# A change to a kernel

A Trainium2 kernel in raw Bass. Each change is traced through the code before it is run; then its result is given, and at the end why.

## The inputs

From the reference program:

~~~python
D_MODEL = 1024
BATCH = 1
SEQ = 512
DEPTH = 2
CHUNK = 64
N_MIXERS = 2
N_A = (DEPTH + 1) // 2
N_B = DEPTH // 2
FOX_HEADS = 16
FOX_HEAD_DIM = D_MODEL // FOX_HEADS
Q_BLOCK = 128
RNN_WIDTH = (4 * D_MODEL // 3) // 128 * 128
RNN_BLOCKS = 16
RNN_BLOCK_W = RNN_WIDTH // RNN_BLOCKS
CONV_WIDTH = 4
RG_C = 8.0
D_FF = (8 * D_MODEL // 3 + 255) // 256 * 256
RMS_EPS = 1e-6
kernel_name = "fox_rglru_macaron_hybrid"
_drawn_inputs = setup_inputs
def setup_inputs(seed: int = 0) -> dict:
    key = jax.random.key(seed)
    ks = jax.random.split(key, 24)
    D, R = D_MODEL, RNN_WIDTH
    a0 = jax.random.uniform(ks[20], (N_B, R), jnp.float32, 0.9, 0.999)
    s0 = a0 ** (1.0 / RG_C)
    return {
        "x": jax.random.normal(ks[0], (BATCH, SEQ, D), jnp.float32),
        "ffn1_norm": _gain(ks[1], (DEPTH, D)),
        "ffn1_w_gu": _normal(ks[2], (DEPTH, D, 2 * D_FF), D),
        "ffn1_w_down": _normal(ks[3], (DEPTH, D_FF, D), D_FF),
        "mix_norm": _gain(ks[4], (DEPTH, D)),
        "ffn2_norm": _gain(ks[5], (DEPTH, D)),
        "ffn2_w_gu": _normal(ks[6], (DEPTH, D, 2 * D_FF), D),
        "ffn2_w_down": _normal(ks[7], (DEPTH, D_FF, D), D_FF),
        "fox_w_in": _normal(ks[8], (N_A, D, 3 * D + FOX_HEADS), D),
        "fox_b_f": 2.0 + 0.5 * jax.random.normal(ks[9], (N_A, FOX_HEADS), jnp.float32),
        "fox_w_out": _normal(ks[10], (N_A, D, D), D),
        "lru_w_in": _normal(ks[11], (N_B, D, 2 * R), D),
        "lru_conv_w": _normal(ks[12], (N_B, CONV_WIDTH, R), CONV_WIDTH),
        "lru_conv_b": 0.02 * jax.random.normal(ks[13], (N_B, R), jnp.float32),
        "lru_w_a": _normal(ks[14], (N_B, RNN_BLOCKS, RNN_BLOCK_W, RNN_BLOCK_W), RNN_BLOCK_W),
        "lru_b_a": 0.02 * jax.random.normal(ks[15], (N_B, R), jnp.float32),
        "lru_w_i": _normal(ks[16], (N_B, RNN_BLOCKS, RNN_BLOCK_W, RNN_BLOCK_W), RNN_BLOCK_W),
        "lru_b_i": 0.02 * jax.random.normal(ks[17], (N_B, R), jnp.float32),
        "lru_lambda": jnp.log(s0) - jnp.log1p(-s0),
        "lru_w_out": _normal(ks[18], (N_B, R, D), R),
        "final_norm": _gain(ks[19], (D,)),
    }
def setup_inputs(seed=0):
    import zlib
    import numpy as np
    out = dict(_drawn_inputs(seed))
    spreads = {}
    factors = {'lru_b_a': 34.257, 'lru_b_i': 21.804}
    for name, (base, spread) in spreads.items():
        noise = np.random.default_rng([zlib.crc32(name.encode()), seed]).standard_normal(out[name].shape)
        drawn = base * np.exp(spread * noise) if base else spread * noise
        out[name] = __import__('jax').numpy.asarray(drawn.astype(out[name].dtype))
    for name, factor in factors.items():
        out[name] = (out[name] * factor).astype(out[name].dtype)
    return out
~~~

## The kernel

This version passes the check below. Parts that the changes do not touch are left out, as marked.

~~~python
from contextlib import ExitStack
import numpy as np
import concourse.bass as bass
from concourse import mybir
F32 = mybir.dt.float32
F32R = mybir.dt.float32r
ALU = mybir.AluOpType
ACT = mybir.ActivationFunctionType
AX = mybir.AxisListType
ts = bass.ts
P = 128
T = 512
D = 1024
DEPTH = 2
HEADS = 16
HEAD_DIM = D // HEADS
R = (4 * D // 3) // 128 * 128
LRU_BLOCKS = 16
LRU_BLOCK = R // LRU_BLOCKS
TAPS = 4
RG_C = 8.0
D_FF = (8 * D // 3 + 255) // 256 * 256
EPS = 1e-6
KD = D // P
KF = D_FF // P
KR = R // P
TT = T // P
HALF_F = KF // 2
N_FFN = 2 * DEPTH
N_NORMS = 3 * DEPTH + 1
MASKED = -1e30
GATE_HALF = 5
BAND = [[i for i in range(KR)
# ... lines 34 to 36 left out
GATE_BLOCKS = sum(len(BAND[m]) for m in range(GATE_HALF))
COL_GAIN = 0
COL_CONV_W = COL_GAIN + N_NORMS * KD
COL_CONV_B = COL_CONV_W + TAPS * KR
COL_B_A = COL_CONV_B + KR
COL_B_I = COL_B_A + KR
COL_LAMBDA = COL_B_I + KR
COL_B_F = COL_LAMBDA + KR
N_PARAMS = COL_B_F + 1
PAIR = 2 * KD * P
DOWN = HALF_F * P
STREAM = [
# ... lines 49 to 57 left out
BASE, COLS, UNIT_COLS = {}, {}, []
for _kind, _n, _cols in STREAM:
    BASE[_kind], COLS[_kind] = len(UNIT_COLS), _cols
    UNIT_COLS += [_cols] * _n
N_UNITS = len(UNIT_COLS)
# ... lines 63 to 67 left out
GATE_UNITS = [BASE["gates_low"] + i for i in range(2)] + [BASE["gates_high"] + i for i in range(2)]
BRANCH_UNITS = [BASE["gate_br_first"]] + [BASE["gate_br_rest"] + j for j in range(KR // 2 - 1)]
FREED = {"gu0": 0, "qk": KF, "gu1": KF + KD, "gu2": 2 * KF + KD, "gu3": 3 * KF + KD}
def build_trunk(nc, x_t, params, gu, down, qk, f_w, v_w, fox_out, rec, gates, gate_br, lru_out, out_t):
    ctx = ExitStack()
    with ctx:
        base = (nc.sbuf_base + 31) // 32 * 32
        nc_room = nc.sbuf_bytes_remaining
        ctx.enter_context(nc.sbuf_tensor("slab", [P, (nc.sbuf_bytes_remaining - 64) // 4], F32))
        end = [0]
        def place(at, name, cols, dt=F32, parts=P):
            return nc.alloc_sbuf_tensor_at(name, [parts, cols], dt, offset=base + 4 * at)
        def area(cols):
            at = end[0]
            end[0] = at + (cols + 7) // 8 * 8
            return at
        def sb(name, cols, dt=F32, parts=P):
            return place(area(cols), name, cols, dt, parts)
        def sem(name):
            return ctx.enter_context(nc.semaphore(name))
# ... lines 88 to 92 left out
        r_bc = sb("r_bc", T)
# ... lines 94 to 118 left out
        q_raw = place(h_area, "q_raw", KD * T)
        k_raw = place(h_area + KD * T, "k_raw", KD * T)
        o_hi = place(h_area, "o_hi", KD * T, F32R)
        o_lo = place(h_area + KD * T, "o_lo", KD * T, F32R)
        at = 2 * KD * T
        v_raw = place(h_area + at, "v_raw", TT * D)
        at += TT * D
        forget = [place(h_area + at + i * 2 * T, f"forget{i}", 2 * T, F32R) for i in range(2)]
        at += 4 * T
        QK_COLS, V_COLS, BLOCK_COLS = 6 * T, 2 * TT * P, P * TT * (TT + 1) // 2
# ... lines 129 to 135 left out
        qk_split = [place(qk_at[i], f"qk_split{i}", QK_COLS, F32R) for i in range(2)]
        v_hi = [place(v_at[i], f"v_hi{i}", V_COLS, F32R) for i in range(2)]
        v_lo = [place(v_at[i] + V_COLS, f"v_lo{i}", V_COLS, F32R) for i in range(2)]
        pt_at = xg_area + QK_COLS + 2 * V_COLS
        PT_COLS = (2 + TT) * 2 * P
# ... lines 141 to 143 left out
        f_pack = place(t_area, "f_pack", 2 * T, F32R, 32 + HEADS)
# ... lines 145 to 154 left out
        ps = [ctx.enter_context(nc.psum_tensor(f"ps{b}", [P, T], F32)) for b in range(8)]
        BANK_DOWN, BANK_SSQ, BANK_TOK, BANK_F = 4, 6, 7, 5
        BANK_PT, BANK_O, BANK_GATE, BANK_V = 4, 6, 4, 4
# ... lines 158 to 184 left out
        f_packed = sem("f_packed")
        rows_in = [sem(f"rows_in{i}") for i in range(2)]
        v_raw_done = sem("v_raw_done")
        pads = sem("pads")
        qk_hi_done = sem("qk_hi_done")
        qk_ready = sem("qk_ready")
        v_hi_done = sem("v_hi_done")
        v_ready = sem("v_ready")
        scores_done = sem("scores_done")
# ... lines 194 to 227 left out
        def gain(n, m):
            return par[:, bass.ds(m + (COL_GAIN + n * KD), 1)]
        def col(base, m):
            return par[:, base + m:base + m + 1]
        def f32(ap):
            return ap.bitcast(F32)
        def rolled(eng, n, body, first=0, last=0, unroll=2):
            for k in range(first):
                body(k, k % unroll)
            turns = (n - first - last) // unroll
            if turns > 0:
                with eng.Fori(0, turns) as i:
                    for s in range(unroll):
                        body(i * unroll + (first + s), (first + s) % unroll)
            for k in range(first + max(turns, 0) * unroll, n):
                body(k, k % unroll)
        def pair_of(h):
            return h // 2
        def v_of_pair(pair):
            return v_raw[:].rearrange("p (t c n) -> p t c n", t=TT, n=HEAD_DIM)[:, :, bass.ds(pair * 2, 2), :]
        def v_view(ap):
            return ap.rearrange("p (t c n) -> p t c n", t=TT, n=HEAD_DIM)[:, :, 0:4:3, :]
        def pt_block(buf, i):
            at_ = (i // 2) * 4 * P
            return buf[:, at_:at_ + (i + 1) * 2 * P].rearrange("p (j n) -> p j n", j=i + 1)[:, :, (i % 2) * P:(i % 2 + 1) * P]
        def ahead(step, h, s, i):
            if not (isinstance(h, int) and h + i // TT >= HEADS):
                step(h + i // TT, s + i // TT, i % TT)
        block = ctx.enter_context(nc.Block())
        @block.sync
        def _(sp_):
            sp_.dma_start(par[:], params).then_inc(par_in, 16)
            for k in range(KD // 2):
                sp_.dma_start(x[:, ts(k, T)], x_t[k]).then_inc(x_tile_in[k], 16)
            def load(dram, base, cols):
                def body(k, s):
                    u = k + base
                    slot = (base + s) % 2
                    if not (isinstance(u, int) and u < 2):
                        sp_.wait_ge(unit_ready, u - 1)
                    sp_.dma_start(w_raw[slot][:, 0:cols],
                                  dram[bass.ds(k, 1)].rearrange("a p n -> (a p) n")).then_inc(raw_in[slot], 16)
                return body
            for kind, n, cols in STREAM:
                dram = {"qk": qk, "f": f_w, "v": v_w, "fox_out": fox_out, "rec": rec, "lru_out": lru_out,
                        "gates_low": gates[0:2], "gates_high": gates[2:4],
                        "gate_br_first": gate_br[0:1], "gate_br_rest": gate_br[1:KR // 2]}.get(kind)
                if dram is None:
                    dram = (gu if kind.startswith("gu") else down)[int(kind[-1])]
                rolled(sp_, n, load(dram, BASE[kind], cols), first=2 if kind == "gu0" else 0)
            for m in range(KD):
                sp_.wait_ge(out_made, m + 1)
                sp_.dma_start(out_t[m], x[:, ts(m, T)]).then_inc(out_in_dram, 16)
            sp_.wait_ge(out_in_dram, 16 * KD)
        @block.gpsimd
        def _(pool):
            pool.memset(eps[:], EPS).then_inc(consts, 1)
            pool.memset(ones[:], 1.0).then_inc(consts, 1)
            pool.memset(ident[:], 1.0).then_inc(consts, 1)
            pool.memset(f32(mask_r[:]), 0.0).then_inc(consts, 1)
            pool.wait_ge(consts, 4)
            pool.affine_select(out=ident[:], in_=ident[:], compare_op=ALU.is_equal, fill=0.0, base=0,
                               pattern=[[-1, P]], channel_multiplier=1).then_inc(consts, 1)
            pool.affine_select(out=mask_r[:], in_=f32(mask_r[:]), compare_op=ALU.is_ge, fill=MASKED, base=0,
                               pattern=[[-1, P]], channel_multiplier=1).then_inc(consts, 1)
            pool.wait_ge(consts, 6)
            pool.tensor_copy(ident_r[:], ident[:]).then_inc(consts, 1)
            pool.sem_inc(pt_ready, 2)
            pool.sem_inc(o_ready, 2)
            n_pads = [0]
            def pad(ap, value):
                if n_pads[0]:
                    pool.wait_ge(pads, n_pads[0])
                pool.memset(f32(ap), value).then_inc(pads, 1)
                n_pads[0] += 1
            def pad_q(i):
                pad(qk_split[i][HEAD_DIM:P, 0:2 * T], 0.0)
                pad(qk_split[i][0:HEAD_DIM, 2 * T:4 * T], 0.0)
            def pad_v(i):
                pad(v_hi[i][:], 0.0)
                pad(v_lo[i][:], 0.0)
            pool.wait_ge(unit_done, BASE["qk"])
            for i in range(2):
                pad(forget[i][:], 0.0)
                pad(forget[i][32:34, 0:T], 1.0)
                pad(forget[i][0:2, T:2 * T], 1.0)
            pad_v(0)
            pool.wait_ge(pads, 8)
            pool.wait_ge(f_packed, 2)
            pad_q(0)
            def rows(h):
                b = h % 2
                if h >= 2:
                    pool.wait_ge(scores_done, (h - 1) * TT)
                for row, cols in ((0, slice(0, T)), (32, slice(T, 2 * T))):
                    pool.dma_start(forget[b][row:row + 2, cols], f_pack[h:h + 33:32, cols]).then_inc(rows_in[b], 16)
            rows(0)
            rows(1)
            pool.wait_ge(unit_done, BASE["fox_out"])
            pad_q(1)
            pad_v(1)
            for h in range(2, HEADS):
                rows(h)
        @block.tensor
        def _(pe):
            def mm3(dst, a_hi, a_lo, b_hi, b_lo, start, stop):
                pe.matmul(dst, a_hi, b_hi, start=start, stop=False)
                pe.matmul(dst, a_hi, b_lo, start=False, stop=False)
                return pe.matmul(dst, a_lo, b_hi, start=False, stop=stop)
            def sum_squares(n):
                pe.wait_ge(ssq_added, KD * (n + 1))
                pe.matmul(ps[BANK_SSQ][:], ones[:], ssq[:], start=True, stop=True).then_inc(ssq_mm, 1)
            def pair_unit(base, pair_base, src_hi, src_lo, bank_free, ready=None, after_first=None):
                def body(j, s):
                    u = j + base
                    slot, bank = (base + s) % 2, 2 * ((pair_base + s) % 2)
                    first = isinstance(j, int) and j == 0
                    pe.wait_ge(unit_ready, u + 1)
                    bank_free(j)
                    for k in range(KD):
                        if first and ready:
                            ready(k)
                        for t in range(2):
                            b = ts(2 * k + t, P)
                            last = mm3(ps[bank + t][:], w_hi[slot][:, b], w_lo[slot][:, b],
                                       src_hi[:, ts(k, T)], src_lo[:, ts(k, T)], k == 0, k == KD - 1)
                    last.then_inc(unit_done, 1)
                    if first and after_first:
                        after_first()
                return body
            def after_two(sem_, before, per_unit):
                def wait(j):
                    if not (isinstance(j, int) and j < 2):
                        pe.wait_ge(sem_, j * per_unit + (before - per_unit))
                return wait
            def xg_wait(n):
                return lambda k: pe.wait_ge(xg_ready, KD * n + k + 1)
            def ffn(f, n):
                gu_k, down_k = f"gu{f}", f"down{f}"
                later = after_two(pair_free, FREED[gu_k], 1)
                def bank_free(j):
                    if f == 1 and isinstance(j, int) and j < 2:
                        pe.wait_ge(x_new, KD * n - KD + KD - 2 + 2 * j)
                    later(j)
                rolled(pe, KF, pair_unit(BASE[gu_k], PAIR_BASE[gu_k], xg_hi, xg_lo, bank_free, xg_wait(n),
                                         lambda: sum_squares(n)), first=2)
                def down_tile(m, s):
# ... lines 375 to 390 left out
            def fox(n):
                def first_stats():
                    sum_squares(n)
                    for tt in range(TT):
                        last = pe.matmul(ps[BANK_TOK][:, tt:tt + 1], ssq[:, ts(tt, P)], ones[:, 0:1],
                                         start=True, stop=True)
                    last.then_inc(tok_mm, 1)
                rolled(pe, KD, pair_unit(BASE["qk"], PAIR_BASE["qk"], xg_hi, xg_lo,
                                         after_two(pair_free, FREED["qk"], 1), xg_wait(n), first_stats), first=2)
                u = BASE["f"]
                pe.wait_ge(unit_ready, u + 1)
# ... lines 402 to 423 left out
                def scores(h, s, i):
# ... lines 425 to 428 left out
                    if i == 0:
                        pe.wait_ge(qk_ready, h + 1)
                        pe.wait_ge(rows_in[s % 2], h * 16 + (32 - 16 * (s % 2)))
                    if isinstance(h, int) and h == 0:
                        pe.wait_ge(v_raw_done, 2 * TT)
# ... lines 434 to 438 left out
                    pe.matmul(ps[i][:, i * P:w], ident_r[:], mask_r[:], start=False, stop=True)\
                        .then_inc(scores_done, 1)
                def transposes(h, s, i):
                    at_ = P * (i * (i + 1) // 2)
                    pe.wait_ge(prob_ready, h * TT + (i + 1))
                    pe.wait_ge(pt_ready, h * TT + (i + 1))
                    for j in range(i + 1):
                        last = pe.transpose(ps[BANK_PT + i % 2][:, ts(j, P)], prob[:, at_ + j * P:at_ + (j + 1) * P],
                                            ident[:])
                    last.then_inc(pt_done, 1)
                def values(h, s, i):
                    vb, even = (s // 2) % 2, s % 2 == 0
                    if even and i == 1:
                        pe.wait_ge(v_ready, pair_of(h) + 1)
                        pe.wait_ge(o_ready, pair_of(h) + 1)
                    pe.wait_ge(pt_ready, h * TT + (i + 3))
                    for j in range(i + 1):
# ... lines 456 to 464 left out
                def attend(h, s):
                    for i in range(TT):
                        ahead(transposes, h, s, i + 1)
                        ahead(scores, h, s, i + 5)
                        if i % 2 == 1:
                            values(h, s, i)
# ... lines 471 to 475 left out
                rolled(pe, KD // 2, pair_unit(BASE["fox_out"], PAIR_BASE["fox_out"], o_hi, o_lo,
                                              after_two(x_new, KD * n, 2),
                                              lambda k: pe.wait_ge(o_ready, k + 3)), first=2)
            def lru(n):
                rolled(pe, KR // 2, pair_unit(BASE["rec"], PAIR_BASE["rec"], xg_hi, xg_lo, after_two(rec_ready, 0, 2),
                                              xg_wait(n), lambda: sum_squares(n)), first=2)
                def gate_tiles(i):
                    u, blk = GATE_UNITS[i], 0
                    pe.wait_ge(unit_ready, u + 1)
                    for m0 in range(GATE_HALF):
# ... lines 486 to 491 left out
                        for t, k in enumerate(BAND[m]):
                            last = mm3(ps[BANK_GATE + g % 4][:], w_hi[u % 2][:, ts(blk, P)], w_lo[u % 2][:, ts(blk, P)],
                                       xc_hi[:, ts(k, T)], xc_lo[:, ts(k, T)], t == 0, t == len(BAND[m]) - 1)
                            blk += 1
                        last.then_inc(unit_done if m0 == GATE_HALF - 1 else gate_mm, 1)
                def branch_free(j):
                    if j < 2:
                        pe.wait_ge(rec_ready, KR - 2 + 2 * j)
                    else:
                        pe.wait_ge(gt_ready, 2 * (j - 1))
                def branch(j):
                    base_ = BRANCH_UNITS[j] - j
                    pair_unit(base_, PAIR_BASE["gate_br_first"], xg_hi, xg_lo, branch_free)(j, j)
# ... lines 505 to 535 left out
        def _(act):
            for k in range(KD // 2, KD):
                act.dma_start(x[:, ts(k, T)], x_t[k]).then_inc(x_tile_in[k], 16)
            def hi_split(u, cols, slot):
                if isinstance(u, int):
                    if u >= N_UNITS:
                        return
                    cols = UNIT_COLS[u]
                act.wait_ge(raw_in[slot], u * 8 + (16 - 8 * slot))
                if not (isinstance(u, int) and u < 2):
                    act.wait_ge(unit_done, u - 1)
                act.activation(w_hi[slot][:, 0:cols], w_raw[slot][:, 0:cols], ACT.Copy).then_inc(hi_done, 1)
            def x_tile(n, m, s):
                c = m + KD * n
                if not (isinstance(c, int) and c < 2):
                    act.wait_ge(ssq_added, c - 1)
                act.wait_ge(x_new, m + (KD * (n - 1) + 1))
                if n < N_NORMS - 1:
                    act.activation(xg_hi[:, ts(m, T)], x[:, ts(m, T)], ACT.Copy, scale=gain(n, m))\
                        .then_inc(xg_hi_done, 1)
                act.activation(sq[:, ts(s, T)], x[:, ts(m, T)], ACT.Square).then_inc(sq_done, 1)
            def root(n):
                act.wait_ge(ssq_mm, n + 1)
                act.activation(r_bc[:], ps[BANK_SSQ][:], ACT.Sqrt, scale=1.0 / D, bias=eps[:]).then_inc(sqrt_done, 1)
            def ffn(f, n):
                gu_k, down_k = f"gu{f}", f"down{f}"
                def gu_unit(j, s):
                    if isinstance(j, int) and j == 0:
                        root(n)
                    hi_split(j + (BASE[gu_k] + 2), PAIR, (BASE[gu_k] + s) % 2)
                    act.wait_ge(g_ready, j + (KF * f + 1))
                    act.activation(g_buf[s][:], g_buf[s][:], ACT.Silu).then_inc(silu_done, 1)
                rolled(act, KF, gu_unit, first=2, last=2)
                def down_tile(m, s):
                    u = m * 2 + (BASE[down_k] + 2)
                    hi_split(u, DOWN, BASE[down_k] % 2)
                    x_tile(n + 1, m, s)
                    hi_split(u + 1, DOWN, (BASE[down_k] + 1) % 2)
                rolled(act, KD, down_tile, last=2)
            def fox(n):
                def qk_unit(j, s):
                    if isinstance(j, int) and j == 0:
                        root(n)
                        act.wait_ge(tok_mm, 1)
                        act.activation(r_tok[:], ps[BANK_TOK][:, 0:TT], ACT.Sqrt, scale=1.0 / D, bias=eps[:])\
                            .then_inc(tok_sqrt, 1)
                    hi_split(j + (BASE["qk"] + 2), PAIR, (BASE["qk"] + s) % 2)
                rolled(act, KD, qk_unit, first=2, last=2)
                hi_split(BASE["f"] + 2, 0, BASE["f"] % 2)
                act.wait_ge(f_step, 2)
                act.activation(fl_b[:], fl_a[:], ACT.Abs).then_inc(f_exp, 1)
                act.wait_ge(f_exp, 1)
                act.activation(fl_b[:], fl_b[:], ACT.Exp, scale=-1.0).then_inc(f_exp, 1)
                act.wait_ge(f_exp, 2)
                act.activation(fl_b[:], fl_b[:], ACT.Ln, scale=1.0, bias=ones[0:HEADS, 0:1]).then_inc(f_exp, 1)
                for i in range(4):
                    u = BASE["v"] + i
                    hi_split(u + 2, 0, u % 2)
                    if i % 2 == 1:
                        c = i // 2
                        act.wait_ge(unit_done, u + 1)
                        act.wait_ge(tok_ready, 1)
                        for tt in range(TT):
                            act.activation(v_raw[:, tt * D + c * T:tt * D + (c + 1) * T], ps[BANK_V * (1 - c) + tt][:],
                                           ACT.Copy, scale=r_tok[:, tt:tt + 1]).then_inc(v_raw_done, 1)
                def q_split(pair, b, e):
                    ro = slice(HEAD_DIM * e, HEAD_DIM * (e + 1))
                    act.activation(qk_split[b][ro, 2 * e * T:(2 * e + 1) * T], q_raw[ro, ts(pair, T)], ACT.Copy,
                                   scale=HEAD_DIM ** -0.5).then_inc(qk_hi_done, 1)
                def k_split(pair, b):
                    act.activation(qk_split[b][:, 4 * T:5 * T], k_raw[:, ts(pair, T)], ACT.Copy).then_inc(qk_hi_done, 1)
                def v_split(pair, b):
                    act.activation(v_view(v_hi[b][:]), v_of_pair(pair), ACT.Copy).then_inc(v_hi_done, 1)
                def exp_block(h, s, i):
                    w, at_ = (i + 1) * P, P * (i * (i + 1) // 2)
                    act.wait_ge(max_done, h * TT + (i + 1))
                    act.activation(prob[:, at_:at_ + w], ps[i][:, 0:w], ACT.Exp, bias=neg_max[:, i:i + 1],
                                   accum_out=row_sum[:, i:i + 1]).then_inc(exp_done, 1)
                def pt_high(h, s, i):
                    w = (i + 1) * P
                    act.wait_ge(pt_done, h * TT + (i + 1))
                    src = ps[BANK_PT + i % 2][:, 0:w].rearrange("p (j n) -> p j n", n=P)
                    act.activation(pt_block(pt_hi, i), src, ACT.Copy).then_inc(pt_hi_done, 1)
                def o_split(pair, b):
                    act.activation(o_hi[:, ts(pair, T)], ps[BANK_O + b][:], ACT.Copy).then_inc(o_hi_done, 1)
                def attend(h, s):
                    nb = (s // 2 + 1) % 2
                    more = not (isinstance(h, int) and h + 2 >= HEADS)
                    for i in range(TT):
                        ahead(exp_block, h, s, i + 3)
                        ahead(pt_high, h, s, i + 1)
                        if more and (s % 2, i) == (0, 0):
                            q_split(pair_of(h) + 1, nb, 0)
                        if more and (s % 2, i) == (0, 2):
                            k_split(pair_of(h) + 1, nb)
                        if (s % 2, i) == (0, 3) and not (isinstance(h, int) and h == 0):
                            o_split(pair_of(h) - 1, nb)
                        if more and (s % 2, i) == (1, 0):
                            q_split(pair_of(h) + 1, nb, 1)
                        if more and (s % 2, i) == (1, 2):
                            v_split(pair_of(h) + 1, nb)
                act.wait_ge(pair_free, FREED["qk"] + KD)
                act.wait_ge(pads, 10)
                q_split(0, 0, 0)
                k_split(0, 0)
# ... lines 641 to 646 left out
                exp_block(0, 0, 2)
                act.wait_ge(pads, 14)
                rolled(act, HEADS, attend, first=2, last=2, unroll=4)
                act.wait_ge(pv_done, HEADS // 2)
                o_split(HEADS // 2 - 1, (HEADS // 2 - 1) % 2)
                def out_unit(j, s):
                    hi_split(j + (BASE["fox_out"] + 2), PAIR, (BASE["fox_out"] + s) % 2)
                    for t in range(2):
                        x_tile(n + 1, j * 2 + t, t)
                rolled(act, KD // 2, out_unit, last=2)
            def lru(n):
                def rec_unit(j, s):
# ... lines 659 to 667 left out
                    for t in range(2):
                        m = j * 2 + t
                        act.wait_ge(conv_step, j * 6 + (5 + t))
                        act.activation(xc_hi[:, ts(m, T)], xc[:, ts(m, T)], ACT.Copy).then_inc(xc_hi_done, 1)
                for j in range(KR // 2):
                    rec_unit(j, j % 2)
# ... lines 674 to 689 left out
                def decay(half):
                    act.wait_ge(gate_out, 2 * GATE_HALF * (half + 1))
                    for m in range(half * GATE_HALF, (half + 1) * GATE_HALF):
                        act.activation(q_lru[:, ts(m, T)], r_gate[:, ts(m, T)], ACT.Tanh, scale=lru_nc[:, m:m + 1])\
                            .then_inc(tanh_done, 1)
                        act.activation(r_gate[:, ts(m, T)], r_gate[:, ts(m, T)], ACT.Exp, scale=lru_c[:, m:m + 1])\
                            .then_inc(a_done, 1)
                        act.wait_ge(a_done, m + 1)
                        if m >= 4:
                            act.wait_ge(q_done, m - 3)
                        act.activation(a2[m % 4][:], r_gate[:, ts(m, T)], ACT.Square).then_inc(a2_done, 1)
                def roots(half):
                    for m in range(half * GATE_HALF, (half + 1) * GATE_HALF):
                        act.wait_ge(q_done, m + 1)
                        act.activation(q_lru[:, ts(m, T)], q_lru[:, ts(m, T)], ACT.Sqrt).then_inc(root_done, 1)
                def gelu(m):
                    act.wait_ge(gt_ready, m + 1)
                    act.activation(gt[:, ts(m, T)], gt[:, ts(m, T)], ACT.Gelu_apprx_tanh).then_inc(gelu_done, 1)
                def y_high(m):
                    act.wait_ge(y_made, m + 1)
                    act.activation(xc_hi[:, ts(m, T)], xc[:, ts(m, T)], ACT.Copy).then_inc(y_hi_done, 1)
                def branch(j):
                    hi_split(BRANCH_UNITS[j] + 2, 0, BRANCH_UNITS[j] % 2)
# ... lines 713 to 728 left out
                def out_tile(m, s):
                    hi_split(m + (BASE["lru_out"] + 2), COLS["lru_out"], (BASE["lru_out"] + s) % 2)
                    x_tile(n + 1, m, s)
# ... lines 732 to 734 left out
            act.wait_ge(lam_exp, 1)
            act.activation(sp[:, KR:2 * KR], sp[:, 0:KR], ACT.Exp, scale=-1.0).then_inc(lam_exp, 1)
            hi_split(0, 0, 0)
            for m in range(KD):
                act.wait_ge(x_tile_in[m], 16)
                act.activation(xg_hi[:, ts(m, T)], x[:, ts(m, T)], ACT.Copy, scale=gain(0, m)).then_inc(xg_hi_done, 1)
                if m >= 2:
                    act.wait_ge(ssq_added, m - 1)
# ... lines 743 to 754 left out
        def _(dve):
            def lo_split(u, cols, slot):
                if isinstance(u, int):
                    if u >= N_UNITS:
                        return
                    cols = UNIT_COLS[u]
                dve.wait_ge(hi_done, u + 1)
                dve.tensor_tensor(w_lo[slot][:, 0:cols], w_raw[slot][:, 0:cols], f32(w_hi[slot][:, 0:cols]),
                                  ALU.subtract).then_inc(unit_ready, 1)
            def norm_low(n, m):
                c = m + KD * n
                if n < N_NORMS - 1:
                    dve.wait_ge(xg_hi_done, c + 1)
                    dve.scalar_tensor_tensor(out=xg_lo[:, ts(m, T)], in0=x[:, ts(m, T)], scalar=gain(n, m),
                                             in1=f32(xg_hi[:, ts(m, T)]), op0=ALU.mult, op1=ALU.subtract)\
                        .then_inc(xg_ready, 1)
            def add_square(n, m, s):
                c = m + KD * n
                dve.wait_ge(sq_done, c + 1)
                dve.wait_ge(ssq_added, c) if not (isinstance(c, int) and c == 0) else None
                dve.tensor_tensor(ssq[:], ssq[:], sq[:, ts(s, T)], ALU.add).then_inc(ssq_added, 1)
            def update_x(n, m, bank, factor):
                dve.scalar_tensor_tensor(out=x[:, ts(m, T)], in0=ps[bank][:], scalar=factor, in1=x[:, ts(m, T)],
                                         op0=ALU.mult, op1=ALU.add).then_inc(x_new, 1)
            def make_r(n):
                dve.wait_ge(sqrt_done, n + 1)
                dve.reciprocal(r_bc[:], r_bc[:]).then_inc(r_ready, 1)
                if n == 1:
                    dve.wait_ge(tok_mm, 1)
                dve.memset(ssq[:], 0.0).then_inc(ssq_zero, 1)
                dve.wait_ge(r_ready, n + 1)
                dve.wait_ge(ssq_zero, n + 2)
            def ffn(f, n):
                gu_k, down_k = f"gu{f}", f"down{f}"
                def gu_unit(j, s):
                    c = j + KF * f
                    bank = 2 * ((PAIR_BASE[gu_k] + s) % 2)
                    if isinstance(j, int) and j == 0:
                        make_r(n)
                    dve.wait_ge(unit_done, j + (BASE[gu_k] + 1))
                    dve.tensor_tensor(g_buf[s][:], ps[bank][:], r_bc[:], ALU.mult).then_inc(g_ready, 1)
                    dve.tensor_tensor(u_buf[s][:], ps[bank + 1][:], r_bc[:], ALU.mult).then_inc(pair_free, 1)
                    lo_split(j + (BASE[gu_k] + 2), PAIR, (BASE[gu_k] + s) % 2)
                    dve.wait_ge(silu_done, c + 1)
# ... lines 799 to 802 left out
                    dve.wait_ge(h_hi_done, c + 1)
                    dve.tensor_tensor(h_lo[:, ts(j, T)], u_buf[s][:], f32(h_hi[:, ts(j, T)]), ALU.subtract)\
                        .then_inc(h_ready, 1)
                rolled(dve, KF, gu_unit, first=2, last=2)
                def down_tile(m, s):
                    u = m * 2 + (BASE[down_k] + 2)
                    lo_split(u, DOWN, BASE[down_k] % 2)
                    dve.wait_ge(unit_done, u)
                    update_x(n + 1, m, BANK_DOWN + s, 0.5)
                    norm_low(n + 1, m)
                    add_square(n + 1, m, s)
                    lo_split(u + 1, DOWN, (BASE[down_k] + 1) % 2)
                rolled(dve, KD, down_tile, last=2)
            def fox(n):
                def qk_unit(j, s):
                    bank = 2 * ((PAIR_BASE["qk"] + s) % 2)
                    if isinstance(j, int) and j == 0:
                        make_r(n)
                        dve.wait_ge(tok_sqrt, 1)
                        dve.reciprocal(r_tok[:], r_tok[:]).then_inc(tok_ready, 1)
                    dve.wait_ge(unit_done, j + (BASE["qk"] + 1))
                    dve.tensor_tensor(q_raw[:, ts(j, T)], ps[bank][:], r_bc[:], ALU.mult)
                    dve.tensor_tensor(k_raw[:, ts(j, T)], ps[bank + 1][:], r_bc[:], ALU.mult).then_inc(pair_free, 1)
                    lo_split(j + (BASE["qk"] + 2), PAIR, (BASE["qk"] + s) % 2)
                rolled(dve, KD, qk_unit, first=2, last=2)
                dve.wait_ge(unit_done, BASE["f"] + 1)
                hp = slice(0, HEADS)
                dve.tensor_tensor(fl_a[:], ps[BANK_F][hp, :], r_bc[hp, :], ALU.mult).then_inc(f_step, 1)
                dve.wait_ge(f_step, 1)
                dve.tensor_scalar(fl_a[:], fl_a[:], par[hp, COL_B_F:COL_B_F + 1], None, ALU.add).then_inc(f_step, 1)
                lo_split(BASE["f"] + 2, 0, BASE["f"] % 2)
                dve.memset(fl_c[:], 1.0).then_inc(f_step, 1)
                dve.wait_ge(f_exp, 3)
                dve.scalar_tensor_tensor(out=fl_a[:], in0=fl_a[:], scalar=0.0, in1=fl_b[:], op0=ALU.min,
                                         op1=ALU.subtract).then_inc(f_step, 1)
                dve.wait_ge(f_step, 4)
                dve.tensor_tensor_scan(fl_b[:], fl_c[:], fl_a[:], 0.0, ALU.mult, ALU.add).then_inc(f_step, 1)
                dve.wait_ge(f_step, 5)
                high, low = slice(0, HEADS), slice(32, 32 + HEADS)
                dve.tensor_copy(f_pack[high, 0:T], fl_b[:]).then_inc(f_step, 1)
                dve.wait_ge(f_step, 6)
                dve.tensor_tensor(f_pack[low, 0:T], fl_b[:], f32(f_pack[high, 0:T]), ALU.subtract).then_inc(f_step, 1)
                dve.wait_ge(f_step, 7)
                for part in (high, low):
                    dve.tensor_scalar(f_pack[part, T:2 * T], f32(f_pack[part, 0:T]), -1.0, None, ALU.mult)\
                        .then_inc(f_packed, 1)
                for i in range(4):
                    lo_split(BASE["v"] + i + 2, 0, (BASE["v"] + i) % 2)
                def q_split(pair, b, e, n_hi):
                    ro = slice(HEAD_DIM * e, HEAD_DIM * (e + 1))
                    dve.wait_ge(qk_hi_done, pair * 3 + n_hi)
                    low = dve.scalar_tensor_tensor(out=qk_split[b][ro, (2 * e + 1) * T:(2 * e + 2) * T],
                                                  in0=q_raw[ro, ts(pair, T)], scalar=HEAD_DIM ** -0.5,
                                                  in1=f32(qk_split[b][ro, 2 * e * T:(2 * e + 1) * T]),
                                                  op0=ALU.mult, op1=ALU.subtract)
                    if e == 1:
                        low.then_inc(qk_ready, 1)
                def k_split(pair, b):
                    dve.wait_ge(qk_hi_done, pair * 3 + 2)
                    dve.tensor_tensor(qk_split[b][:, 5 * T:6 * T], k_raw[:, ts(pair, T)],
                                      f32(qk_split[b][:, 4 * T:5 * T]), ALU.subtract).then_inc(qk_ready, 1)
                def v_split(pair, b):
                    dve.wait_ge(v_hi_done, pair + 1)
                    dve.tensor_tensor(v_view(v_lo[b][:]), v_of_pair(pair), v_view(f32(v_hi[b][:])), ALU.subtract)\
                        .then_inc(v_ready, 1)
                def max_block(h, s, i):
                    dve.wait_ge(scores_done, h * TT + (i + 1))
                    dve.tensor_reduce(neg_max[:, i:i + 1], ps[i][:, 0:(i + 1) * P], AX.X, ALU.max,
                                      negate=True).then_inc(max_done, 1)
                def normalise(h, s, i):
                    w, at_ = (i + 1) * P, P * (i * (i + 1) // 2)
                    dve.wait_ge(exp_done, h * TT + (i + 1))
                    dve.reciprocal(row_rcp[:, i:i + 1], row_sum[:, i:i + 1]).then_inc(rcp_done, 1)
                    dve.wait_ge(rcp_done, h * TT + (i + 1))
                    dve.tensor_scalar(prob[:, at_:at_ + w], prob[:, at_:at_ + w], row_rcp[:, i:i + 1], None, ALU.mult)\
                        .then_inc(prob_ready, 1)
                def pt_low(h, s, i):
                    w = (i + 1) * P
                    src = ps[BANK_PT + i % 2][:, 0:w].rearrange("p (j n) -> p j n", n=P)
                    dve.wait_ge(pt_hi_done, h * TT + (i + 1))
                    dve.tensor_tensor(pt_block(pt_lo, i), src, f32(pt_block(pt_hi, i)), ALU.subtract).then_inc(pt_ready, 1)
                def o_split(pair, b):
                    dve.wait_ge(o_hi_done, pair + 1)
                    dve.tensor_tensor(o_lo[:, ts(pair, T)], ps[BANK_O + b][:], f32(o_hi[:, ts(pair, T)]),
                                      ALU.subtract).then_inc(o_ready, 1)
                def attend(h, s):
                    nb = (s // 2 + 1) % 2
                    more = not (isinstance(h, int) and h + 2 >= HEADS)
                    for i in range(TT):
                        ahead(normalise, h, s, i + 2)
                        ahead(max_block, h, s, i + 4)
                        ahead(pt_low, h, s, i + 1)
                        if more and (s % 2, i) == (0, 0):
                            q_split(pair_of(h) + 1, nb, 0, 1)
                        if more and (s % 2, i) == (0, 2):
                            k_split(pair_of(h) + 1, nb)
                        if (s % 2, i) == (0, 3) and not (isinstance(h, int) and h == 0):
                            o_split(pair_of(h) - 1, nb)
                        if more and (s % 2, i) == (1, 0):
                            q_split(pair_of(h) + 1, nb, 1, 3)
                        if more and (s % 2, i) == (1, 2):
                            v_split(pair_of(h) + 1, nb)
                q_split(0, 0, 0, 1)
                k_split(0, 0)
                q_split(0, 0, 1, 3)
                v_split(0, 0)
                max_block(0, 0, 0)
                max_block(0, 0, 1)
                normalise(0, 0, 0)
                max_block(0, 0, 2)
                normalise(0, 0, 1)
                max_block(0, 0, 3)
                pt_low(0, 0, 0)
                rolled(dve, HEADS, attend, first=2, last=2, unroll=4)
                o_split(HEADS // 2 - 1, (HEADS // 2 - 1) % 2)
                def out_unit(j, s):
                    bank = 2 * ((PAIR_BASE["fox_out"] + s) % 2)
                    dve.wait_ge(unit_done, j + (BASE["fox_out"] + 1))
                    for t in range(2):
                        update_x(n + 1, j * 2 + t, bank + t, 1.0)
                    norm_low(n + 1, j * 2)
                    dve.wait_ge(xg_hi_done, j * 2 + (KD * (n + 1) + 2))
                    m = j * 2 + 1
                    dve.scalar_tensor_tensor(out=xg_lo[:, ts(m, T)], in0=x[:, ts(m, T)], scalar=gain(n + 1, m),
                                             in1=f32(xg_hi[:, ts(m, T)]), op0=ALU.mult, op1=ALU.subtract)\
                        .then_inc(xg_ready, 1)
                    add_square(n + 1, j * 2, 0)
                    add_square(n + 1, m, 1)
                    lo_split(j + (BASE["fox_out"] + 2), PAIR, (BASE["fox_out"] + s) % 2)
                rolled(dve, KD // 2, out_unit, last=2)
            def lru(n):
                dve.memset(rec_pad[0][:, 0:TAPS - 1], 0.0)
                dve.memset(rec_pad[1][:, 0:TAPS - 1], 0.0)
                def rec_unit(j, s):
                    bank = 2 * ((PAIR_BASE["rec"] + s) % 2)
                    if isinstance(j, int) and j == 0:
                        make_r(n)
                    dve.wait_ge(unit_done, j + (BASE["rec"] + 1))
# ... lines 941 to 960 left out
                def conv_count(j, tap, t):
                    return j * 6 + (2 * (tap - 1) + t + 1)
                for j in range(KR // 2):
                    rec_unit(j, j % 2)
                def gate_tiles(i):
                    if i % 2 == 1:
                        for m in range((i // 2) * GATE_HALF, (i // 2 + 1) * GATE_HALF):
                            dve.wait_ge(gate_out, i * GATE_HALF + m % GATE_HALF + 1)
                            dve.tensor_tensor(xc[:, ts(m, T)], gi[m % 2][:], xc[:, ts(m, T)], ALU.mult).then_inc(gi_used, 1)
                    lo_split(GATE_UNITS[i] + 2, 0, GATE_UNITS[i] % 2)
                def one_minus_a2(m):
                    qm = q_lru[:, ts(m, T)]
                    dve.wait_ge(tanh_done, m + 1)
                    dve.wait_ge(a2_done, m + 1)
                    dve.scalar_tensor_tensor(out=qm, in0=a2[m % 4][:], scalar=1.0, in1=qm, op0=ALU.add, op1=ALU.mult)\
                        .then_inc(q_done, 1)
                def recur(m):
                    xm, qm = xc[:, ts(m, T)], q_lru[:, ts(m, T)]
                    dve.wait_ge(root_done, m + 1)
                    dve.tensor_tensor(xm, qm, xm, ALU.mult).then_inc(b_done, 1)
                    dve.wait_ge(b_done, m + 1)
                    dve.wait_ge(a_done, m + 1)
                    dve.tensor_tensor_scan(qm, r_gate[:, ts(m, T)], xm, 0.0, ALU.mult, ALU.add).then_inc(scan_done, 1)
                def gated(m):
                    dve.wait_ge(scan_done, m + 1)
                    dve.wait_ge(gelu_done, m + 1)
                    dve.tensor_tensor(xc[:, ts(m, T)], q_lru[:, ts(m, T)], gt[:, ts(m, T)], ALU.mult).then_inc(y_made, 1)
                def y_low(m):
                    dve.wait_ge(y_hi_done, m + 1)
                    dve.tensor_tensor(xc_lo[:, ts(m, T)], xc[:, ts(m, T)], f32(xc_hi[:, ts(m, T)]), ALU.subtract)\
                        .then_inc(y_ready, 1)
                def branch(j):
                    bank = 2 * ((PAIR_BASE["gate_br_first"] + j) % 2)
                    dve.wait_ge(unit_done, BRANCH_UNITS[j] + 1)
                    for t in range(2):
                        dve.tensor_tensor(gt[:, ts(2 * j + t, T)], ps[bank + t][:], r_bc[:], ALU.mult).then_inc(gt_ready, 1)
                    lo_split(BRANCH_UNITS[j] + 2, 0, BRANCH_UNITS[j] % 2)
                low, high = range(GATE_HALF), range(GATE_HALF, KR)
# ... lines 999 to 1018 left out
                def out_tile(m, s):
                    dve.wait_ge(unit_done, m + (BASE["lru_out"] + 1))
                    update_x(n + 1, m, BANK_DOWN + s, 1.0)
                    norm_low(n + 1, m)
                    add_square(n + 1, m, s)
                    lo_split(m + (BASE["lru_out"] + 2), COLS["lru_out"], (BASE["lru_out"] + s) % 2)
# ... lines 1025 to 1037 left out
            def step(ins):
                n_step[0] += 1
                ins.then_inc(lam_step, 1)
                dve.wait_ge(lam_step, n_step[0])
# ... lines 1042 to 1061 left out
            for m in range(KD):
                dve.scalar_tensor_tensor(out=x[:, ts(m, T)], in0=x[:, ts(m, T)], scalar=gain(N_NORMS - 1, m),
                                         in1=r_bc[:], op0=ALU.mult, op1=ALU.mult).then_inc(out_made, 1)
def lay_out(a):
    def pairs(w, groups, n):
        if groups == 2:
            return w.reshape(KD, P, 2, n, P).transpose(3, 1, 0, 2, 4).reshape(n, P, PAIR)
        return w.reshape(KD, P, n, 2, P).transpose(2, 1, 0, 3, 4).reshape(n, P, PAIR)
    def interleave(w1, w2):
        return [w[i] for i in range(DEPTH) for w in (w1, w2)]
    cols = []
# ... lines 1073 to 1111 left out
def kernel(**inputs):
# ... lines 1113 to 1116 left out
    for name, a in lay_out({k: np.asarray(v) for k, v in inputs.items()}).items():
        a = np.ascontiguousarray(a)
        arrays[f"in_{name}_dram"] = a
        args.append(nc.dram_tensor(f"in_{name}_dram", a.shape, mybir.dt.from_np(a.dtype), kind="ExternalInput").ap())
    args.append(nc.dram_tensor("out_dram", (KD, P, T), F32, kind="ExternalOutput").ap())
# ... lines 1122 to 1125 left out
~~~

## The check

Each version is built for the chip and then run in the instruction-level simulator with its race detector on. The run must end, and the outputs must be finite and agree with the reference within bounds. A version can fail by a data race, a semaphore race, a deadlock, NaN or inf, wrong values, a read of memory that it has not written, or a refusal by the build. The simulator fills memory that was never written with NaN and refuses most reads of bytes that still belong to an earlier tile.

## Change 1, to the kernel above

~~~diff
--- before.py
+++ after.py
@@ -250,6 +250,25 @@
         def pt_block(buf, i):
             at_ = (i // 2) * 4 * P
             return buf[:, at_:at_ + (i + 1) * 2 * P].rearrange("p (j n) -> p j n", j=i + 1)[:, :, (i % 2) * P:(i % 2 + 1) * P]
+        def q_low(eng, pair, e, n_hi):
+            b, ro, at_ = qk_split[pair % 2], slice(HEAD_DIM * e, HEAD_DIM * (e + 1)), 2 * e * T
+            eng.wait_ge(qk_hi_done, 3 * pair + n_hi)
+            return eng.tensor_tensor(b[ro, at_ + T:at_ + 2 * T], q_raw[ro, ts(pair, T)], f32(b[ro, at_:at_ + T]),
+                                     ALU.subtract)
+        def q_even_low(eng, pair):
+            q_low(eng, pair, 0, 1)
+        def k_low(eng, pair):
+            b = qk_split[pair % 2]
+            eng.wait_ge(qk_hi_done, 3 * pair + 2)
+            eng.tensor_tensor(b[:, 5 * T:6 * T], k_raw[:, ts(pair, T)], f32(b[:, 4 * T:5 * T]), ALU.subtract)\
+                .then_inc(qk_ready, 1)
+        def q_odd_low(eng, pair):
+            q_low(eng, pair, 1, 3).then_inc(qk_ready, 1)
+        def v_low(eng, pair):
+            b = pair % 2
+            eng.wait_ge(v_hi_done, pair + 1)
+            eng.tensor_tensor(v_view(v_lo[b][:]), v_of_pair(pair), v_view(f32(v_hi[b][:])), ALU.subtract)\
+                .then_inc(v_ready, 1)
         def ahead(step, h, s, i):
             if not (isinstance(h, int) and h + i // TT >= HEADS):
                 step(h + i // TT, s + i // TT, i % TT)
@@ -268,13 +287,31 @@
                     sp_.dma_start(w_raw[slot][:, 0:cols],
                                   dram[bass.ds(k, 1)].rearrange("a p n -> (a p) n")).then_inc(raw_in[slot], 16)
                 return body
+            def rows(h):
+                if h == 0:
+                    sp_.wait_ge(f_packed, 2)
+                    sp_.wait_ge(pads, 6)
+                if h >= 2:
+                    sp_.wait_ge(scores_done, (h - 1) * TT)
+                for row, cols_ in ((0, slice(0, T)), (32, slice(T, 2 * T))):
+                    sp_.dma_start(f32(forget[h % 2][row:row + 2, cols_]), f32(f_pack[h:h + 33:32, cols_]))\
+                        .then_inc(rows_in[h % 2], 16)
             for kind, n, cols in STREAM:
                 dram = {"qk": qk, "f": f_w, "v": v_w, "fox_out": fox_out, "rec": rec, "lru_out": lru_out,
                         "gates_low": gates[0:2], "gates_high": gates[2:4],
                         "gate_br_first": gate_br[0:1], "gate_br_rest": gate_br[1:KR // 2]}.get(kind)
                 if dram is None:
                     dram = (gu if kind.startswith("gu") else down)[int(kind[-1])]
-                rolled(sp_, n, load(dram, BASE[kind], cols), first=2 if kind == "gu0" else 0)
+                if kind == "fox_out":
+                    rows(0)
+                    rows(1)
+                    for k in range(n):
+                        load(dram, BASE[kind], cols)(k, k)
+                        if k == 1:
+                            for h in range(2, HEADS):
+                                rows(h)
+                else:
+                    rolled(sp_, n, load(dram, BASE[kind], cols), first=2 if kind == "gu0" else 0)
             for m in range(KD):
                 sp_.wait_ge(out_made, m + 1)
                 sp_.dma_start(out_t[m], x[:, ts(m, T)]).then_inc(out_in_dram, 16)
@@ -312,22 +349,18 @@
                 pad(forget[i][32:34, 0:T], 1.0)
                 pad(forget[i][0:2, T:2 * T], 1.0)
             pad_v(0)
-            pool.wait_ge(pads, 8)
             pool.wait_ge(f_packed, 2)
             pad_q(0)
-            def rows(h):
-                b = h % 2
-                if h >= 2:
-                    pool.wait_ge(scores_done, (h - 1) * TT)
-                for row, cols in ((0, slice(0, T)), (32, slice(T, 2 * T))):
-                    pool.dma_start(forget[b][row:row + 2, cols], f_pack[h:h + 33:32, cols]).then_inc(rows_in[b], 16)
-            rows(0)
-            rows(1)
             pool.wait_ge(unit_done, BASE["fox_out"])
             pad_q(1)
             pad_v(1)
-            for h in range(2, HEADS):
-                rows(h)
+            for pair in range(1, HEADS // 2):
+                q_even_low(pool, pair)
+                k_low(pool, pair)
+                pool.wait_ge(qk_ready, 2 * pair + 1)
+                q_odd_low(pool, pair)
+                pool.wait_ge(qk_ready, 2 * pair + 2)
+                v_low(pool, pair)
         @block.tensor
         def _(pe):
             def mm3(dst, a_hi, a_lo, b_hi, b_lo, start, stop):
@@ -600,8 +633,8 @@
                                            ACT.Copy, scale=r_tok[:, tt:tt + 1]).then_inc(v_raw_done, 1)
                 def q_split(pair, b, e):
                     ro = slice(HEAD_DIM * e, HEAD_DIM * (e + 1))
-                    act.activation(qk_split[b][ro, 2 * e * T:(2 * e + 1) * T], q_raw[ro, ts(pair, T)], ACT.Copy,
-                                   scale=HEAD_DIM ** -0.5).then_inc(qk_hi_done, 1)
+                    act.activation(qk_split[b][ro, 2 * e * T:(2 * e + 1) * T], q_raw[ro, ts(pair, T)], ACT.Copy)\
+                        .then_inc(qk_hi_done, 1)
                 def k_split(pair, b):
                     act.activation(qk_split[b][:, 4 * T:5 * T], k_raw[:, ts(pair, T)], ACT.Copy).then_inc(qk_hi_done, 1)
                 def v_split(pair, b):
@@ -821,7 +854,8 @@
                         dve.wait_ge(tok_sqrt, 1)
                         dve.reciprocal(r_tok[:], r_tok[:]).then_inc(tok_ready, 1)
                     dve.wait_ge(unit_done, j + (BASE["qk"] + 1))
-                    dve.tensor_tensor(q_raw[:, ts(j, T)], ps[bank][:], r_bc[:], ALU.mult)
+                    dve.scalar_tensor_tensor(out=q_raw[:, ts(j, T)], in0=ps[bank][:], scalar=HEAD_DIM ** -0.5,
+                                             in1=r_bc[:], op0=ALU.mult, op1=ALU.mult)
                     dve.tensor_tensor(k_raw[:, ts(j, T)], ps[bank + 1][:], r_bc[:], ALU.mult).then_inc(pair_free, 1)
                     lo_split(j + (BASE["qk"] + 2), PAIR, (BASE["qk"] + s) % 2)
                 rolled(dve, KD, qk_unit, first=2, last=2)
@@ -848,23 +882,6 @@
                         .then_inc(f_packed, 1)
                 for i in range(4):
                     lo_split(BASE["v"] + i + 2, 0, (BASE["v"] + i) % 2)
-                def q_split(pair, b, e, n_hi):
-                    ro = slice(HEAD_DIM * e, HEAD_DIM * (e + 1))
-                    dve.wait_ge(qk_hi_done, pair * 3 + n_hi)
-                    low = dve.scalar_tensor_tensor(out=qk_split[b][ro, (2 * e + 1) * T:(2 * e + 2) * T],
-                                                  in0=q_raw[ro, ts(pair, T)], scalar=HEAD_DIM ** -0.5,
-                                                  in1=f32(qk_split[b][ro, 2 * e * T:(2 * e + 1) * T]),
-                                                  op0=ALU.mult, op1=ALU.subtract)
-                    if e == 1:
-                        low.then_inc(qk_ready, 1)
-                def k_split(pair, b):
-                    dve.wait_ge(qk_hi_done, pair * 3 + 2)
-                    dve.tensor_tensor(qk_split[b][:, 5 * T:6 * T], k_raw[:, ts(pair, T)],
-                                      f32(qk_split[b][:, 4 * T:5 * T]), ALU.subtract).then_inc(qk_ready, 1)
-                def v_split(pair, b):
-                    dve.wait_ge(v_hi_done, pair + 1)
-                    dve.tensor_tensor(v_view(v_lo[b][:]), v_of_pair(pair), v_view(f32(v_hi[b][:])), ALU.subtract)\
-                        .then_inc(v_ready, 1)
                 def max_block(h, s, i):
                     dve.wait_ge(scores_done, h * TT + (i + 1))
                     dve.tensor_reduce(neg_max[:, i:i + 1], ps[i][:, 0:(i + 1) * P], AX.X, ALU.max,
@@ -886,26 +903,14 @@
                     dve.tensor_tensor(o_lo[:, ts(pair, T)], ps[BANK_O + b][:], f32(o_hi[:, ts(pair, T)]),
                                       ALU.subtract).then_inc(o_ready, 1)
                 def attend(h, s):
-                    nb = (s // 2 + 1) % 2
-                    more = not (isinstance(h, int) and h + 2 >= HEADS)
                     for i in range(TT):
                         ahead(normalise, h, s, i + 2)
                         ahead(max_block, h, s, i + 4)
                         ahead(pt_low, h, s, i + 1)
-                        if more and (s % 2, i) == (0, 0):
-                            q_split(pair_of(h) + 1, nb, 0, 1)
-                        if more and (s % 2, i) == (0, 2):
-                            k_split(pair_of(h) + 1, nb)
                         if (s % 2, i) == (0, 3) and not (isinstance(h, int) and h == 0):
-                            o_split(pair_of(h) - 1, nb)
-                        if more and (s % 2, i) == (1, 0):
-                            q_split(pair_of(h) + 1, nb, 1, 3)
-                        if more and (s % 2, i) == (1, 2):
-                            v_split(pair_of(h) + 1, nb)
-                q_split(0, 0, 0, 1)
-                k_split(0, 0)
-                q_split(0, 0, 1, 3)
-                v_split(0, 0)
+                            o_split(pair_of(h) - 1, (s // 2 + 1) % 2)
+                for low in (q_even_low, k_low, q_odd_low, v_low):
+                    low(dve, 0)
                 max_block(0, 0, 0)
                 max_block(0, 0, 1)
                 normalise(0, 0, 0)
~~~

### Trace

1. The hunks, in order.
 - New helpers `q_low`, `q_even_low`, `k_low`, `q_odd_low`, `v_low` take an engine. They read `q_raw`/`k_raw`/`v_raw` and the hi parts, write lo parts of `qk_split` and `v_lo`, wait on `qk_hi_done`/`v_hi_done`, and raise `qk_ready`/`v_ready`.
 - SP: `rows` moves here, with `f32` casts and waits on `f_packed`, `pads` and `scores_done`. The `fox_out` loads become a Python loop with rows in between.
 - Pool: `rows` and `wait_ge(pads, 8)` go. Lo splits for pairs 1..7 arrive.
 - Act `q_split` loses its scale.
 - DVE `qk_unit` puts 0.125 into `q_raw`.
 - DVE loses its lo splits, except pair 0 through the helpers.

2. Scale. Before, hi = round(q·0.125) and lo = q·0.125 − hi. Now `q_raw` is `(ps * 0.125) * r_bc`, hi is a Copy of it, and lo is `q_raw - hi`. 0.125 is a power of two, so the values are the same. The instruction takes one PSUM tensor (`ps[bank]`) and one SBUF tensor (`r_bc`), so VectorE's limit of one PSUM input holds. Only the two splits read `q_raw`, and both lost the factor. The arithmetic is unchanged.

3. Is the pad count still right? `forget` takes three pads for each of two buffers, counts 1..6; `pad_v(0)` makes 8, `pad_q(0)` 10, `pad_q(1)` 12, `pad_v(1)` 14. Each pad waits for the previous count, so SP's `pads >= 6` means every `forget` memset has landed before a row DMA. Act's waits for 10 and 14 still match. The removed 8 is covered by the chain: the first pad of `pad_q(0)` itself waits for 8.

4. Row DMAs on SP. Each is two partitions, for example `f_pack[15:48:32]` = rows 15 and 47 of 48, so in bounds; the partition step is in dim 0. The Trainium skill's DMA page says a float32r source is read as float32, so a float32r destination is a cast, and casts are GpSimd-only. Both sides are bitcast to F32 here, so no cast remains, and the bytes in `f_pack` were already rounded by DVE's F32R writes. `forget` already receives F32-typed memsets under `f32(ap)` before PE reads it.
 Counts: PE waits `h*16 + (32 - 16*(s%2))`, giving 32 at h=0, 32 at h=1 and 64 at h=2. Two DMAs of 16 per head on `rows_in[h%2]` give exactly those totals. `rows(2)` waits `scores_done >= 4`, so head 0 has finished with buffer 0 and with its wait before the next increments start. At h=15 the wait is 56, head 13 complete.

5. Can SP block itself? All v loads precede `rows(0)`. The last, v3, needs `unit_ready >= BASE["v"]+2`, that is v1 split; DVE does it in `lo_split(BASE["f"] + 2)`, before waiting for `f_exp`. Act does its `hi_split` of v1 before its f chain. So v3 is issued, then `f_packed` reaches 2 with no need of a fox_out load. `pads >= 6` needs only `unit_done >= BASE["qk"]`.
 Then fox_out 0 waits for v2 split and fox_out 1 for v3 split, both supplied by Act and DVE from raw units already loaded. Act's `hi_split` of fox_out 0 and 1 in its v loop gets those two loads. Rows 2..15 come next, then loads 2 and 3. Unit 2 is first wanted in Act's `out_unit`, after `attend`, so the late load blocks nothing. Slots: `(base + k) % 2` equals the old rolled slot. No cycle.

6. Pool lo splits, pair 1. Act's order is q even (`qk_hi_done` 4), k (5), q odd (6). The helpers wait for 3+1, 3+2, 3+3, in line. `qk_ready` starts at 2 from DVE; `k_low` makes 3 and `q_odd_low` 4, matching Pool's own waits `2*pair+1` and `2*pair+2`. PE wants `h+1` = 3 for head 2 and 4 for head 3. For pair 7 the counts are 15 and 16, and the waits at heads 14 and 15 agree. Act's `more` permits pairs 1..7 and Pool's range is 1..7.

7. `q_even_low` has no increment. Does PE at `qk_ready >= 3` see it? Pool's cores each own 16 partitions and take the next instruction only after finishing their share. `k_low` spans all 128 partitions, so its completion covers the cores that wrote partitions 0..63. A GPSIMD hazard is reading what another core wrote; here each core reads only its own partitions, and the inputs come from Act or DVE behind semaphores.

8. Two engines now raise `qk_ready` and `v_ready`. Could Pool's increment stand in for DVE's? Act's `q_split` for pair 1 in `attend(0)` follows `exp_block(0, 0, 3)`, which waits `max_done >= 4`. DVE issues those `max_block`s after `q_odd_low(0)` and `v_low(0)` in its FIFO. So `qk_hi_done` 4, hence Pool's first increment, comes after both DVE increments; `v_hi_done` 2 comes later still. Ordered.

9. Overwrites. Is buffer `pair%2` free for the lo write? Before writing the hi part, Act at head 2p passes `exp_block(2p, 3)`, which needs scores of head 2p, so pair p−1's scores are over on PE. Pool follows through `qk_hi_done`. For v, at odd heads i=2, Act has already passed `pt_high` of the head, whose transposes PE issued after the previous pair's `values`.
 Conversely, can Act overwrite hi before a late Pool read? PE's scores of head 2p+1 wait for `q_odd_low(p)`, and `values` of head 2p wait for `v_low(p)`; Act's reuse follows those.
 `o_hi` aliases `q_raw` and `o_lo` aliases `k_raw`: `o_split(p-1)` happens at head 2p, i=3, after pair p−1's scores, hence after Pool's reads. Closed.

10. Pads against the lo writes: `pad_v(1)` zeroes `v_lo[1]`, and Pool's `v_low(1)` overwrites part. It waits `v_hi_done >= 2`, raised by Act after `pads >= 14`. `v_low(0)` on DVE follows Act's `pads >= 10`.

11. Progress: PE's `scores(2, 0)` is issued in `attend(0)` at i=3 and needs Act's `k_split` at i=2, which depends on head 1 block 1, issued at i=0. Pool waits only on Act and itself once pads are finished, and those need `unit_done >= BASE["fox_out"]`, which v's matmuls supply. `scores(4, 0)`, in `attend(2)`, needs `qk_ready` 5 in the same way.

12. Operand legality: Pool reads and writes SBUF only, with start partitions 0 or 64 matched across operands. F32R output on Pool already exists in `ident_r`. The v views have the same shapes as DVE's. DVE's pair-0 inputs start in one quadrant.

13. Left out: parts of `scores`, `values`, `fox` and the STREAM list. The printed lines fix the counts of `pads`, `rows_in` and `qk_ready`. The riskiest access is Pool's unsignalled `q_even_low` before PE's head-2 scores; `k_low(...).then_inc(qk_ready, 1)` on all partitions closes it. A smaller doubt is a builder objection to the F32-typed DMA into `forget`. No fault was found, so a pass is forecast.

Verdict before the run: it passes the check (chance of passing: 83 in 100).

### Result

The version passed the check.

## Why change 1 passed

A near version failed with a data race:

~~~text
RaceCondition: Serialization hazard (Pool instruction with Q7 core 0 reading SBUF partitions 64-79 then Pool instruction with Q7 core 4 reading SBUF partitions 64-79): the earlier instruction is Pool instruction #29 and engine Pool is only synchronized with Pool instructions through #28 when the current instruction issues; two Q7 cores both reading, or both writing, the same 16 SBUF partitions at the same time can corrupt data and hang the Pool engine (seen on trn2 hardware). Make the Pool engine wait for the earlier instruction's completion before it issues the current one.
Earlier instruction:
[cut]
~~~

From that version to this one:

~~~diff
--- before.py
+++ after.py
@@ -356,6 +356,10 @@
             pad_v(1)
             for pair in range(1, HEADS // 2):
-                for low in (q_even_low, k_low, q_odd_low, v_low):
-                    low(pool, pair)
+                q_even_low(pool, pair)
+                k_low(pool, pair)
+                pool.wait_ge(qk_ready, 2 * pair + 1)
+                q_odd_low(pool, pair)
+                pool.wait_ge(qk_ready, 2 * pair + 2)
+                v_low(pool, pair)
         @block.tensor
         def _(pe):
~~~

The easiest place to break was the Pool loop, where `q_odd_low` works on partitions 64 to 127 between `k_low` and `v_low`, which span all 128. Q7 cores are counted from the operand's start partition. In `q_odd_low` core 0 therefore handles partitions 64-79, while in `k_low` and `v_low` core 4 handles them. Without a wait, a core may begin the next Pool instruction while another still runs the earlier one.

The near version issued the four helpers back to back. Its message names core 0 on partitions 64-79, then core 4 on the same ones, with the earlier instruction not waited for. That order fits `q_odd_low` followed by `v_low` (likely; the named instructions are cut). The line `pool.wait_ge(qk_ready, 2 * pair + 2)` stands between them: DVE raises `qk_ready` to 2 for pair 0, and `q_odd_low` brings it to `2 * pair + 2`. The companion `pool.wait_ge(qk_ready, 2 * pair + 1)` covers `k_low` before `q_odd_low`, where core 4 precedes core 0.

`q_even_low` starts at partition 0, so cores 0 to 3 keep the same partitions in `k_low`. The same holds from `v_low` to the next pair's `q_even_low`. No wait is needed there.

On a chip. No chip run of this version is shown, and a pass in the simulator leaves that open.

The trace in hindsight. The forecast was right, but the protecting waits were checked only as counts in step 6. Step 7 is false: "here each core reads only its own partitions". In `q_odd_low`, cores 0 to 3 work on partitions 64 to 127, which cores 4 to 7 handle in `k_low` and `v_low`. Its remark that `k_low` covers `q_even_low` holds. The pass settles step 13's doubt about the F32-typed DMA into `forget`. Steps 9 and 11 rested partly on left-out lines of `scores` and `values`.

To carry over. When elementwise work moves to Pool, compare the start partitions of Pool's instructions: where they differ and the partitions overlap, check that Pool waits for the earlier instruction's completion before issuing the later one.
